# A change to a kernel

A Trainium2 kernel in raw Bass. Each change is traced through the code before it is run; then its result is given, and at the end why.

## The inputs

From the reference program:

~~~python
D_MODEL = 2048
BATCH = 1
SEQ = 256
DEPTH = 2
N_A = (DEPTH + 1) // 2
N_B = DEPTH - N_A
D_RNN = D_MODEL
LRU_BLOCK = 256
N_BLK = D_RNN // LRU_BLOCK
CONV_W = 4
LRU_C = 8.0
N_HEADS = D_MODEL // 128
NOPE_D = 128
ROPE_D = 64
QK_D = NOPE_D + ROPE_D
V_D = 128
Q_LORA = 512
KV_LORA = 512
ROPE_THETA = 10000.0
Q_BLOCK = 128
D_FF = ((8 * D_MODEL // 3 + 255) // 256) * 256
NORM_EPS = 1e-6
kernel_name = "yoco_rglru_mla_hybrid"
_drawn_inputs = setup_inputs
def setup_inputs(seed: int = 0) -> dict:
    key = jax.random.key(seed)
    ks = jax.random.split(key, 32)
    f32 = jnp.float32
    def w(k, shape, fan_in):
        return jax.random.normal(k, shape, f32) * (fan_in ** -0.5)
    def gain(k, shape):
        return 1.0 + 0.02 * jax.random.normal(k, shape, f32)
    def bias(k, shape):
        return 0.02 * jax.random.normal(k, shape, f32)
    x = jax.random.normal(ks[0], (BATCH, SEQ, D_MODEL), f32)
    offset = jax.random.randint(ks[1], (BATCH, 1), 0, 1024, dtype=jnp.int32)
    positions = offset + jnp.arange(SEQ, dtype=jnp.int32)[None, :]
    u = jax.random.uniform(ks[2], (N_A, D_RNN), f32, minval=0.9, maxval=0.999)
    a0 = u ** (1.0 / LRU_C)
    lru_lambda = jnp.log(a0) - jnp.log1p(-a0)
    return {
        "x": x,
        "positions": positions,
        "norm_mix": gain(ks[3], (DEPTH, D_MODEL)),
        "norm_ffn": gain(ks[4], (DEPTH, D_MODEL)),
        "lru_w_in": w(ks[5], (N_A, D_MODEL, 2 * D_RNN), D_MODEL),
        "lru_b_in": bias(ks[6], (N_A, 2 * D_RNN)),
        "lru_conv_w": w(ks[7], (N_A, CONV_W, D_RNN), CONV_W),
        "lru_conv_b": bias(ks[8], (N_A, D_RNN)),
        "lru_w_gate": w(ks[9], (N_A, N_BLK, LRU_BLOCK, 2 * LRU_BLOCK), LRU_BLOCK),
        "lru_b_gate": bias(ks[10], (N_A, N_BLK, 2 * LRU_BLOCK)),
        "lru_lambda": lru_lambda,
        "lru_w_out": w(ks[11], (N_A, D_RNN, D_MODEL), D_RNN),
        "lru_b_out": bias(ks[12], (N_A, D_MODEL)),
        "kv_norm_in": gain(ks[13], (D_MODEL,)),
        "w_dkv": w(ks[14], (D_MODEL, KV_LORA + ROPE_D), D_MODEL),
        "kv_latent_norm": gain(ks[15], (KV_LORA,)),
        "w_ukv": w(ks[16], (KV_LORA, N_HEADS, NOPE_D + V_D), KV_LORA),
        "k_norm": gain(ks[17], (QK_D,)),
        "w_dq": w(ks[18], (N_B, D_MODEL, Q_LORA), D_MODEL),
        "q_latent_norm": gain(ks[19], (N_B, Q_LORA)),
        "w_uq": w(ks[20], (N_B, Q_LORA, N_HEADS, QK_D), Q_LORA),
        "q_norm": gain(ks[21], (N_B, QK_D)),
        "w_o": w(ks[22], (N_B, N_HEADS * V_D, D_MODEL), N_HEADS * V_D),
        "ffn_w_in": w(ks[23], (DEPTH, D_MODEL, 2 * D_FF), D_MODEL),
        "ffn_w_out": w(ks[24], (DEPTH, D_FF, D_MODEL), D_FF),
    }
def setup_inputs(seed=0):
    import zlib
    import numpy as np
    out = dict(_drawn_inputs(seed))
    spreads = {}
    factors = {'norm_mix': 4.633,
     'norm_ffn': 2.833,
     'lru_b_gate': 8.0,
     'kv_norm_in': 8.0,
     'kv_latent_norm': 8.0,
     'k_norm': 8.0,
     'q_latent_norm': 8.0,
     'q_norm': 8.0,
     'lru_b_out': 2.974}
    for name, (base, spread) in spreads.items():
        noise = np.random.default_rng([zlib.crc32(name.encode()), seed]).standard_normal(out[name].shape)
        drawn = base * np.exp(spread * noise) if base else spread * noise
        out[name] = __import__('jax').numpy.asarray(drawn.astype(out[name].dtype))
    for name, factor in factors.items():
        out[name] = (out[name] * factor).astype(out[name].dtype)
    return out
~~~

## The kernel

This version passes the check below. Parts that the changes do not touch are left out, as marked.

~~~python
from contextlib import ExitStack
import numpy as np
import concourse.bass as bass
from concourse import mybir
F32 = mybir.dt.float32
F32R = mybir.dt.float32r
I32 = mybir.dt.int32
ALU = mybir.AluOpType
ACT = mybir.ActivationFunctionType
AX = mybir.AxisListType
P = 128
SEQ = 256
NT = SEQ // P
D = 2048
KT = D // P
FF = 5632
W = 512
KC = 4
FB = FF // W
NB = D // W
HEADS, NOPE, ROPE, QK, VD = 16, 128, 64, 192, 128
PAIRS = HEADS // 2
KV_LORA = Q_LORA = 512
DKV = KV_LORA + ROPE
# ... lines 25 to 32 left out
C_LOUT = C_GEL + 16
# ... lines 34 to 37 left out
C_PAIR = C_DQ + 4
C_WO = C_PAIR + 2 * PAIRS
# ... lines 40 to 42 left out
DOWN_C = (C_LOUT, C_DOWN0, C_WO, C_DOWN1)
DOWN_G = (4, FB, 4, FB)
DOWN_G0 = (0, 4, 4 + FB, 8 + FB)
HI0 = {"x": 0, "lru": 16, 0: 80, 1: 96, "mix": 112, 2: 128}
LO0 = {"x": 0, 0: 16, 1: 32, "mix": 48, 2: 64}
G_MIX0, G_FFN0, G_KV, G_MIX1, G_FFN1, G_CKV, G_CQ, G_KN, G_QN = 0, 16, 32, 48, 64, 80, 84, 88, 89
ROWS_A = 90
B_IN, CONV_W, CONV_B = 0, 32, 96
# ... lines 51 to 56 stand in the diff
TWO_PI += (float(2 * np.pi - sum(TWO_PI)),)
PI_DOWN = 3.1415925
def build_program(nc, a, out):
    x, positions = a["x"], a["positions"]
    ctx = ExitStack()
    with ctx:
        def sb(name, shape, dt=F32, stack=ctx):
            return stack.enter_context(nc.sbuf_tensor(name, shape, dt))
        def sem(name):
            return ctx.enter_context(nc.semaphore(name))
# ... lines 67 to 75 stand in the diff
        mask = sb("mask", [P, 3 * P])
        cols = sb("cols", [P, 3, P])
# ... lines 78 to 82 left out
        with nc.sbuf_tensor("feat", [P, 4 * FB, SEQ], F32) as feat:
# ... lines 84 to 102 left out
        with ExitStack() as over:
# ... lines 104 to 110 left out
            posf = sb("posf", [P, NT], F32, over)
            sp = sb("sp", [P, 6, KT], F32, over)
# ... lines 113 to 118 stand in the diff
        gi = gtmp[:, :, :].rearrange("p t w -> p (t w)").rearrange("p (a b) -> p a b", a=4)
        probs = utmp[:, :, :].rearrange("p a b -> p (a b)")[:, 0:2 * 3 * P].rearrange("p (e k) -> p e k", e=2)
        sq = gtmp[:, :, :].rearrange("p t w -> p (t w)")[:, 0:NT * 2 * QK].rearrange("p (t e d) -> p t e d", t=NT, e=2)
        junk = utmp[:, :, :].rearrange("p a b -> p (a b)")[:, 0:2 * W].rearrange("p (t w) -> p t w", t=NT)
        ps = [ctx.enter_context(nc.psum_tensor(f"bank{i}", [P, W], F32)) for i in range(8)]
        SS_X, SS_D, SS_T, RS = 0, 2, 10, 12
# ... lines 125 to 133 left out
        raw_in = [sem(f"raw_in{s}") for s in range(4)]
        w_hi_done = sem("w_hi_done")
        w_lo_done = sem("w_lo_done")
        chunk_used = sem("chunk_used")
# ... lines 138 to 152 left out
        rstd_done = sem("rstd_done")
        ms_done = sem("ms_done")
        act_hi_done = sem("act_hi_done")
        act_lo_done = sem("act_lo_done")
# ... lines 157 to 182 left out
        h_sq = sem("h_sq")
        silu_done = sem("silu_done")
# ... lines 185 to 191 stand in the diff
        c_rstd = sem("c_rstd")
        c_norm = sem("c_norm")
# ... lines 194 to 245 left out
        VEC_A, VEC_ALL, ROPE_ALL = 16 * 9, 16 * len(vec_loads), 16 * len(rope_in_loads)
        @block.sync
# ... lines 248 to 257 stand in the diff
            for s in range(4):
                load(0, s, tile_rows(w_in, s * KC * P, D))
            for dst, src in vec_loads[9:]:
                sp_.dma_start(dst, src, allow_slow_non_contiguous=True).then_inc(vec_bc_in, 16)
# ... lines 262 to 265 left out
            for s in range(4):
                load(C_GATE // 4, s, tile_rows(gate_rows, s * KC * P, 0))
            with sp_.Fori(0, NB) as j:
                for s in range(4):
# ... lines 270 to 290 stand in the diff
            w_ukv = a["w_ukv"].rearrange("c h d -> c (h d)")
            w_uq = a["w_uq"][0].rearrange("c h d -> c (h d)")
# ... lines 293 to 299 stand in the diff
            up(a["ffn_w_in"][1], C_UP1)
            down(a["ffn_w_out"][1], C_DOWN1, FB)
            out_v = out[0].rearrange("(t p) d -> p t d", p=P)
            for b in range(NB):
                sp_.wait_ge(h_done, 3 * NB + b + 1)
                sp_.dma_start(out_v[:, :, b * W:(b + 1) * W], h[:, :, b * W:(b + 1) * W]).then_inc(stored, 16)
            sp_.wait_ge(stored, 16 * NB)
        def col(row_tile, c):
            return cols[:, row_tile, c:c + 1]
        def stat(c, n=1):
            return stats[:, c:c + n]
        gain = {"x": G_MIX0, 0: G_FFN0, 1: G_KV, "mix": G_MIX1, 2: G_FFN1}
        def hT_psum(b, q):
            return ps[2 * b + q // 2][:, (q % 2) * SEQ:(q % 2 + 1) * SEQ]
# ... lines 314 to 331 left out
        def gate_block_done(eng, n):
            if n % 2:
                eng.wait_ge(chunk_used, C_GATE + n // 2 + 1)
            else:
                eng.wait_ge(gate_half, n // 2 + 1)
        def source_ready(eng, d, g):
            if d == 0:
                eng.wait_ge(y_done, g + 1)
            elif d == 2:
                eng.wait_ge(o_done, 2 * g + 2)
# ... lines 342 to 354 stand in the diff
            def split(m, s, of_pair=False):
                if isinstance(m, int) and 4 * m + s >= CHUNKS:
                    return
                size = chunk_size(4 * m + s if isinstance(m, int) else s + (C_PAIR if of_pair else 0))
                act.wait_ge(raw_in[s], 16 * m + 16)
                if not (isinstance(m, int) and m == 0):
                    act.wait_ge(chunk_used, 4 * m + s - 3)
                A.activation(flat_chunk(w_hi, s, size), flat_chunk(raw, s, size), ACT.Copy).then_inc(w_hi_done, 1)
            def act_tiles(kind, b):
                if kind != "x":
                    act.wait_ge(hT_mm, kind * NB + b + 1)
                for q in range(4):
                    k = 4 * b + q
                    if kind == "x":
# ... lines 369 to 374 stand in the diff
            def squares(d, b):
# ... lines 376 to 382 left out
            def stationary(d, g, slot):
                source_ready(act, d, g)
                if not isinstance(g, int) or g >= 4:
                    act.wait_ge(chunk_used, 4 * g + (DOWN_C[d] - 4))
                elif d == 2:
                    act.wait_ge(chunk_used, DOWN_C[d] - (g == 0))
# ... lines 389 to 403 stand in the diff
                            squares(d, b)
                            if b >= 1:
                                act_tiles(d, b - 1)
                        split(g + (DOWN_C[d] // 4 + 1), b)
                if DOWN_G[d] > 4:
                    group(0, act_slot(1))
                    group(1, act_slot(2))
                    with act.Fori(0, (DOWN_G[d] - 3) // 2) as i:
                        for u in range(2):
                            group(2 * i + (2 + u), act_slot(3 + u))
                else:
                    for g in range(DOWN_G[d] - 1):
# ... lines 416 to 441 stand in the diff
            act.wait_ge(x_in[1], 16)
# ... lines 443 to 449 stand in the diff
                A.activation(act_hi[:, k, :], xT_psum(0, k), ACT.Copy,
                             scale=col(0, gain["x"] + k)).then_inc(act_hi_done, 1)
# ... lines 452 to 592 left out
            def pair(m, u, live=True, mid=True, old=True, first=False, last=False):
# ... lines 594 to 616 left out
                if mid:
                    act.wait_ge(t_mm, p)
                    A.activation(knT[:, :, :].rearrange("p e s -> p (e s)"), ps[4][:, :], ACT.Copy, scale=col(0, G_KN))
                    A.activation(qnT[:, :, :].rearrange("p e s -> p (e s)"), ps[5][:, :], ACT.Copy,
                                 scale=col(0, G_QN)).then_inc(t_act, 1)
# ... lines 622 to 655 left out
            down(3)
# ... lines 657 to 668 stand in the diff
                                              in1=act_hi[:, k, :].bitcast(F32), op0=ALU.mult, op1=ALU.subtract)
            def act_tiles(kind, b):
                for q in range(4):
                    k = 4 * b + q
                    if kind == "x":
                        dve.wait_ge(act_hi_done, k + 1)
                    elif q % 2 == 0:
# ... lines 676 to 681 stand in the diff
                dve.wait_ge(chunk_used, DOWN_C[d] + 4 * (DOWN_G[d] - 1) + b + 1)
# ... lines 683 to 688 left out
            def stationary(g, slot, n):
# ... lines 690 to 711 stand in the diff
                    with dve.Fori(0, (DOWN_G[d] - 3) // 2) as i:
# ... lines 713 to 718 left out
                if d < 3:
                    dve.wait_ge(h_sq, NB * (d + 1))
                    if d:
                        dve.wait_ge(rstd_done, d)
# ... lines 723 to 748 stand in the diff
                n_prep[0] += 1
# ... lines 750 to 752 left out
            V.tensor_tensor_reduce(xn[:, 0, :], h[:, 0, :], h[:, 0, :], 1.0, 0.0, ALU.mult, ALU.add,
                                   stat(SS_X)).then_inc(x_sq[0], 1)
# ... lines 755 to 765 left out
            def columns(r, n_rows):
                dve.wait_ge(cols_mm, r + 1)
                V.tensor_copy(cols[:, r, 0:n_rows], ps[3 + r][:, 0:n_rows]).then_inc(cols_done, 1)
            dve.wait_ge(ident_done, 1)
            dve.wait_ge(x_rstd, 1)
            V.tensor_scalar(diag[:, 0, :], ident[:, :], stat(RS), None, ALU.mult).then_inc(x_diag, 1)
            columns(0, ROWS_A)
            V.tensor_scalar(xn[:, 0, W:D], h[:, 0, W:D], stat(RS), None, ALU.mult).then_inc(xn_dve, 1)
            dve.wait_ge(x_rstd, 2)
            V.tensor_scalar(diag[:, 1, :], ident[:, :], stat(RS + 1), None, ALU.mult).then_inc(x_diag, 1)
            def first_split(kk):
                if kk < KC - 1:
# ... lines 778 to 784 stand in the diff
                lo_tile(k, xT_psum(0, k), col(0, gain["x"] + k)).then_inc(act_lo_done, 1)
# ... lines 786 to 801 left out
            def convolve(j):
                for w in (3, 2, 1, 0):
                    for q in range(4):
                        k = 4 * j + q
                        tap = col(1, CONV_W + KT * w + k)
                        src, dst = utmp[:, q, w:w + SEQ], feat[:, k, :]
# ... lines 808 to 817 left out
            for n in range(C_REC, C_GATE):
# ... lines 819 to 827 left out
                if n == 5:
                    dve.wait_ge(lam_exp, 1)
                    y, s1, s2, q1 = sp[:, 1, :], sp[:, 3, :], sp[:, 4, :], sp[:, 5, :]
# ... lines 831 to 1096 left out
        def _(pe):
            T = nc.tensor
            def products(outs, k, t_of, s, kk, c0, width, first, last):
                for t in range(NT):
                    hi, lo = (buf[:, k, t * P:(t + 1) * P] for buf in (act_hi, act_lo))
                    passes = ((hi, w_hi), (hi, w_lo), (lo, w_hi))
                    for n, (x_part, w_part) in enumerate(passes):
                        wp = t_of(w_part, s, kk)[:, c0:c0 + width]
# ... lines 1105 to 1111 stand in the diff
                    if kk == at and between:
                        between()
                    i = products(outs, k0 + kk, rows_of, s, kk, 0, width, first and kk == 0, last and kk == KC - 1)
                i.then_inc(chunk_used, 1)
            def transpose_h(d, b):
                pe.wait_ge(h_done, d * NB + b + 1)
                for q in range(4):
                    for t in range(NT):
# ... lines 1120 to 1138 stand in the diff
                        pe.wait_ge(q_norm, PAIRS)
                    elif d == 2 and b == 2:
# ... lines 1141 to 1157 stand in the diff
                    with pe.Fori(0, (DOWN_G[d] - 3) // 2) as i:
                        for u in range(2):
                            group(2 * i + (2 + u), act_slot(2 + u))
                else:
# ... lines 1162 to 1193 stand in the diff
            def transpose_x(b):
                if b == 0:
                    pe.wait_ge(x_diag, 2)
                else:
                    pe.wait_ge(act_lo_done, 4 * b)
# ... lines 1199 to 1212 left out
            transpose_x(0)
            def lru_tiles(idx, s, kks, move, first, last):
# ... lines 1215 to 1221 stand in the diff
                return i
            def in_tiles(idx, s, kks):
                return lru_tiles(idx, s, kks, lambda kk: (act_hi[:, 4 * s + kk, :], act_lo[:, 4 * s + kk, :]),
                                 s == 0 and kks[0] == 0, s == 3 and kks[-1] == 3)
            def in_block(idx, m):
                for s in range(4):
                    pe.wait_ge(w_lo_done, 4 * m + s + 1)
                    in_tiles(idx, s, range(4)).then_inc(chunk_used, 1)
# ... lines 1230 to 1395 left out
    result = run_bass_kernel_spmd(nc, [feeds], core_ids=[0])
    return result.results[0]["out"]
~~~

## The check

Each version is built for the chip and then run in the instruction-level simulator with its race detector on. The run must end, and the outputs must be finite and agree with the reference within bounds. A version can fail by a data race, a semaphore race, a deadlock, NaN or inf, wrong values, a read of memory that it has not written, or a refusal by the build. The simulator fills memory that was never written with NaN and refuses most reads of bytes that still belong to an earlier tile.

## Change 1, to the kernel above

~~~diff
--- before.py
+++ after.py
@@ -51,6 +51,12 @@
 ROWS_B = 112
 B_GATE, LAM = 0, 32
 ROWS_C = 48
+LO_TILES = 18
+LO_AT = (0, 10, 6, 14)
+SIDE_AT = 12
+S_UNITS = (2, 4, 6)
+FIRST_ORDER = (2, 0, 1, 3)
+S_BLOCKS = FB - 1
 def act_slot(g):
     return 4 * g if g < 2 else 8 + 4 * (g % 2)
 TWO_PI = (6.28125, float(np.floor((2 * np.pi - 6.28125) * 2 ** 20) / 2 ** 20))
@@ -67,9 +73,19 @@
         h = sb("h", [P, NT, D])
         act_hi = sb("act_hi", [P, KT, SEQ], F32R)
         act_lo = sb("act_lo", [P, KT, SEQ], F32R)
-        raw = sb("raw", [P, 4, KC, W])
-        w_hi = sb("w_hi", [P, 4, KC, W], F32R)
-        w_lo = sb("w_lo", [P, 4, KC, W], F32R)
+        with nc.sbuf_tensor("raw", [P, 4, KC, W], F32) as raw_t:
+            pass
+        raw_lo_t = sb("raw_lo", [P, 4, KC, W], F32R)
+        w_hi_t = sb("w_hi", [P, 4, KC, W], F32R)
+        with nc.sbuf_tensor("t_raw", [P, LO_TILES, W], F32) as t_raw:
+            pass
+        w_lo_t = sb("w_lo", [P, LO_TILES, W], F32R)
+        raw, raw_lo, w_hi = ([t[:, s, :, :] for s in range(4)] for t in (raw_t, raw_lo_t, w_hi_t))
+        w_lo = [w_lo_t[:, LO_AT[s]:LO_AT[s] + KC, :] for s in range(4)]
+        def side_tiles(t, r):
+            return t[:, SIDE_AT + 3 * r:SIDE_AT + 3 * r + 3, :].rearrange("p a n -> p (a n)").rearrange(
+                "p (j r c) -> p j r c", j=3, r=4)
+        s_hi, s_lo = side_tiles(w_lo_t, 0), side_tiles(w_lo_t, 1)
         gtmp = sb("gtmp", [P, NT, W])
         utmp = sb("utmp", [P, 4, 260])
         ident = sb("ident", [P, P])
@@ -113,6 +129,9 @@
             diag = sb("diag", [P, NT, P], F32, over)
         feat = sb("feat_all", [P, 4 * FB, SEQ])
         flat = feat[:, :, :].rearrange("p a b -> p (a b)")
+        side_a = feat[:, 32:38, :].rearrange("p (j k) s -> p j k s", j=3)
+        side = feat[:, 38:44, :].rearrange("p a s -> p (a s)").rearrange("p (j r c) -> p j r c", j=3, r=4)
+        mix = utmp[:, :, :].rearrange("p a b -> p (a b)")[:, 0:2 * W].rearrange("p (t w) -> p t w", t=NT)
         xn = flat[:, 0:NT * D].rearrange("p (t d) -> p t d", t=NT)
         ckr = flat[:, 0:NT * DKV].rearrange("p (t d) -> p t d", t=NT)
         cq = flat[:, 5 * SEQ:5 * SEQ + NT * Q_LORA].rearrange("p (t d) -> p t d", t=NT)
@@ -185,7 +204,18 @@
         g_done = sem("g_done")
         gT_mm = sem("gT_mm")
         gT_act = sem("gT_act")
-        gT_dve = sem("gT_dve")
+        side_copied = sem("side_copied")
+        side_done = sem("side_done")
+        u_side = sem("u_side")
+        side_hi = sem("side_hi")
+        side_lo = sem("side_lo")
+        t_sum = sem("t_sum")
+        sum_hi = sem("sum_hi")
+        p1_done = sem("p1_done")
+        u_step = sem("u_step")
+        u_done = sem("u_done")
+        c_gate = sem("c_gate")
+        r_done = sem("r_done")
         ckr_done = sem("ckr_done")
         c_sq = sem("c_sq")
         cq_sq = sem("cq_sq")
@@ -248,10 +278,10 @@
         def _(sp_):
             for t in range(NT):
                 sp_.dma_start(h[:, t, :], x[0, t * P:(t + 1) * P, :]).then_inc(x_in[t], 16)
-            def load(m, s, src, dst=None):
+            def load(m, s, src, dst=None, in_place=False):
                 if not (isinstance(m, int) and m == 0):
-                    sp_.wait_ge(w_lo_done, 4 * m + s - 3)
-                sp_.dma_start(raw[:, s, :, :] if dst is None else dst, src).then_inc(raw_in[s], 16)
+                    sp_.wait_ge(chunk_used if in_place else w_lo_done, 4 * m + s - 3)
+                sp_.dma_start(raw[s] if dst is None else dst, src).then_inc(raw_in[s], 16)
             def tile_rows(w, r, c, width=W):
                 return w[r:r + KC * P, :].rearrange("(k p) n -> p k n", p=P)[:, :, bass.ds(c, width)]
             w_in = a["lru_w_in"][0]
@@ -270,21 +300,29 @@
                     load(j + C_GEL // 4, s, tile_rows(w_in, s * KC * P, j * W))
             def down(w, c0, groups):
                 by_group = w.rearrange("(g k p) n -> p g k n", k=KC, p=P)
-                with sp_.Fori(0, groups) as g:
+                if groups == FB:
+                    for n, b in enumerate(FIRST_ORDER):
+                        load(c0 // 4, n, by_group[:, 0, :, b * W:(b + 1) * W], in_place=True)
+                with sp_.Fori(int(groups == FB), groups) as g:
                     for b in range(NB):
                         src = by_group[:, bass.ds(g, 1), :, b * W:(b + 1) * W]
                         load(g + c0 // 4, b, src.rearrange("p g k n -> p (g k) n"))
             def up(w, c0):
-                with sp_.Fori(0, FB) as i:
-                    for c in range(8):
-                        col = i * W + (c // 4) * FF
-                        load(2 * i + (c0 // 4 + c // 4), c % 4, tile_rows(w, (c % 4) * KC * P, col))
+                by_half = w.rearrange("(k p) (f n) -> p f k n", p=P, f=2)
+                def unit(i, u, at, in_place):
+                    load(2 * i + ((c0 + u) // 4), u % 4, by_half[:, :, 2 * u:2 * u + 2, at],
+                         raw[u % 4].rearrange("p (f k) n -> p f k n", f=2), in_place)
+                for u in range(8):
+                    unit(0, u, slice(0, W), u >= 4)
+                with sp_.Fori(1, FB) as i:
+                    for u in range(8):
+                        unit(i, u, bass.ds(i * W, W), True)
             down(a["lru_w_out"][0], C_LOUT, 4)
             up(a["ffn_w_in"][0], C_UP0)
             down(a["ffn_w_out"][0], C_DOWN0, FB)
             for j in range(8):
                 src = a["w_dkv"][2 * j * P:(2 * j + 2) * P, :].rearrange("(k p) n -> p k n", p=P)
-                dst = raw[:, j % 4, :, :].rearrange("p k n -> p (k n)")[:, 0:2 * DKV]
+                dst = raw[j % 4].rearrange("p k n -> p (k n)")[:, 0:2 * DKV]
                 load((C_DKV + j) // 4, j % 4, src, dst.rearrange("p (k n) -> p k n", k=2))
             for s in range(4):
                 load(C_DQ // 4, s, tile_rows(a["w_dq"][0], s * KC * P, 0))
@@ -293,7 +331,7 @@
             with sp_.Fori(0, PAIRS // 2) as i:
                 for u in range(2):
                     load(i + C_PAIR // 4, 2 * u, tile_rows(w_ukv, 0, i * (2 * W) + u * W))
-                    dst = raw[:, 2 * u + 1, :, :].rearrange("p k n -> p (k n)")[:, 0:KC * 2 * QK]
+                    dst = raw[2 * u + 1].rearrange("p k n -> p (k n)")[:, 0:KC * 2 * QK]
                     load(i + C_PAIR // 4, 2 * u + 1, tile_rows(w_uq, 0, i * (4 * QK) + u * 2 * QK, 2 * QK),
                          dst.rearrange("p (k n) -> p k n", k=KC))
             down(a["w_o"][0], C_WO, 4)
@@ -342,13 +380,22 @@
             else:
                 f0 = FB * (d // 2)
                 eng.wait_ge(gT_act, g + (f0 + 1))
-                eng.wait_ge(gT_dve, g + (f0 + 1))
         def chunk_size(n):
             if C_DKV <= n < C_DQ:
                 return 2 * DKV
             return KC * 2 * QK if C_PAIR <= n < C_WO and n % 2 else KC * W
         def flat_chunk(buf, s, size):
-            return buf[:, s, :, :].rearrange("p k n -> p (k n)")[:, 0:size]
+            return buf[s].rearrange("p k n -> p (k n)")[:, 0:size]
+        def is_sum(i, u):
+            return u in S_UNITS and not (isinstance(i, int) and i in (0, FB))
+        def unit_no(f, i, u):
+            return 3 * i + (3 * (S_BLOCKS * f - 1) + S_UNITS.index(u))
+        def banks_of(odd):
+            return (ps[4:8], ps[0:4]) if odd else (ps[0:4], ps[4:8])
+        def sum_tiles(t, s):
+            return t[:, LO_AT[s]:LO_AT[s] + 3, :]
+        def sum_hi_tiles(s):
+            return w_lo_t[:, LO_AT[s] + 3:LO_AT[s] + 6, :]
         @block.scalar
         def _(act):
             A = nc.scalar
@@ -369,6 +416,11 @@
                         act.wait_ge(xT_mm, k + 1)
                     A.activation(act_hi[:, k, :], xT_psum(b, q) if kind == "x" else hT_psum(b, q), ACT.Copy,
                                  scale=col(0, gain[kind] + k)).then_inc(act_hi_done, 1)
+                    if kind in (0, 2) and b and q == 1:
+                        for n in range(2):
+                            i = A.activation(side_a[:, b - 1, n, :], hT_psum(b, n), ACT.Copy,
+                                             scale=col(0, gain[kind] + 4 * b + n))
+                        i.then_inc(side_copied, 1)
                     if kind == 1 and q % 2:
                         A.activation(feat[:, k - 1:k + 1, :].rearrange("p a b -> p (a b)"), ps[2 * b + q // 2][:, :],
                                      ACT.Copy).then_inc(hT_copied, 1)
@@ -389,15 +441,28 @@
                 else:
                     act.wait_ge(chunk_used, DOWN_C[d] - 3 + g)
                 A.activation(act_hi[:, slot:slot + 4, :], feat[:, bass.ds(4 * g, 4), :], ACT.Copy).then_inc(st_hi, 1)
-            def gT_out(i, n):
+            def gT_out(i, n, banks):
                 act.wait_ge(gT_mm, n)
-                A.activation(feat[:, bass.ds(4 * i, 2), :], ps[4][:, :].rearrange("p (a b) -> p a b", a=2),
-                             ACT.Copy).then_inc(gT_act, 1)
+                for a, bank in enumerate(banks):
+                    e = A.activation(feat[:, bass.ds(4 * i + 2 * a, 2), :],
+                                     bank[:, :].rearrange("p (a b) -> p a b", a=2), ACT.Copy)
+                e.then_inc(gT_act, 1)
+            def split_sums(m, s, q):
+                act.wait_ge(raw_in[s], 16 * m + 16)
+                act.wait_ge(chunk_used, 4 * m + s - 3)
+                A.activation(w_hi[s][:, 0:2, :], raw[s][:, 0:2, :], ACT.Copy)
+                A.activation(w_hi[s][:, 3, :], raw[s][:, 3, :], ACT.Copy)
+                act.wait_ge(t_sum, 3 * q + 1)
+                A.activation(sum_hi_tiles(s)[:, 0:2, :], sum_tiles(t_raw, s)[:, 0:2, :], ACT.Copy).then_inc(sum_hi, 1)
+                act.wait_ge(t_sum, 3 * q + 2)
+                A.activation(w_hi[s][:, 2, :], raw[s][:, 2, :], ACT.Copy).then_inc(sum_hi, 1)
+                act.wait_ge(t_sum, 3 * q + 3)
+                A.activation(sum_hi_tiles(s)[:, 2, :], sum_tiles(t_raw, s)[:, 2, :], ACT.Copy).then_inc(w_hi_done, 1)
             def down(d):
                 def group(g, slot_next, last=False):
                     for b in range(NB):
-                        if b == 0 and isinstance(g, int) and g == 0 and d in (1, 3):
-                            gT_out(FB - 1, FB * (d // 2) + FB)
+                        if b == 1 and isinstance(g, int) and g == 0 and d in (1, 3):
+                            gT_out(FB - 1, FB * (d // 2) + FB, ps[6:8])
                         if b == 0 and not last:
                             stationary(d, g + 1, slot_next)
                         if last and d < 3:
@@ -416,26 +481,47 @@
                         group(g, act_slot(g + 1))
                 group(DOWN_G[d] - 1, None, last=True)
             def up(f, c0, d):
-                def body(i, first):
-                    for c in range(8):
-                        if c == 1 and first:
-                            act_tiles(d, 3)
-                        if c == 0 and not first:
-                            gT_out(i - 1, i + FB * f)
-                        if c == 3:
-                            act.wait_ge(chunk_used, 8 * i + (c0 + 4))
-                            if first:
-                                act.wait_ge(rstd_done, d + 1)
+                def silu(t, src):
+                    return A.activation(gtmp[:, t, :], src, ACT.Silu, scale=stat(RS + 2 * (d + 1) + t))
+                def following(i, u):
+                    i, u = i + u // 4, (u + 4) % 8
+                    if is_sum(i, u):
+                        split_sums(2 * i + ((c0 + u) // 4), u % 4, unit_no(f, i, u))
+                    else:
+                        split(2 * i + ((c0 + u) // 4), u % 4)
+                def body(i, odd):
+                    result, shared = banks_of(odd)
+                    for u in range(8):
+                        if u == 0:
+                            gT_out(i - 1, i + FB * f, shared[0:2])
+                        if u == 6:
+                            act.wait_ge(chunk_used, 8 * i + (c0 + 7))
+                            A.activation(gtmp[:, 0, :], shared[0][:, :], ACT.Copy).then_inc(p1_done, 1)
+                        if u == 7:
                             for t in range(NT):
-                                k = A.activation(gtmp[:, t, :], ps[t][:, :], ACT.Silu,
-                                                 scale=stat(RS + 2 * (d + 1) + t))
+                                act.wait_ge(c_gate, 2 * i + (2 * S_BLOCKS * f - 1 + t))
+                                k = silu(t, gtmp[:, t, :])
                             k.then_inc(silu_done, 1)
-                        split(2 * i + ((c0 + c + 4) // 4), c % 4)
-                        if c == 5 and isinstance(i, int) and i == FB - 1:
+                        following(i, u)
+                        if u == 5 and isinstance(i, int) and i == FB - 1:
                             stationary(d + 1, 0, act_slot(0))
-                body(0, True)
-                with act.Fori(1, FB - 1) as i:
-                    body(i, False)
+                for u in range(8):
+                    if u == 1:
+                        act_tiles(d, 3)
+                    if u == 3:
+                        act.wait_ge(side_done, f + 1)
+                        A.activation(s_hi, side, ACT.Copy).then_inc(side_hi, 1)
+                    if u == 7:
+                        act.wait_ge(chunk_used, c0 + 8)
+                        act.wait_ge(rstd_done, d + 1)
+                        for t in range(NT):
+                            k = silu(t, ps[2 * t][:, :])
+                        k.then_inc(silu_done, 1)
+                    following(0, u)
+                with act.Fori(0, S_BLOCKS // 2 - 1) as j:
+                    body(2 * j + 1, True)
+                    body(2 * j + 2, False)
+                body(FB - 2, True)
                 body(FB - 1, False)
             for dst, src in vec_loads[:9]:
                 act.dma_start(dst, src, allow_slow_non_contiguous=True).then_inc(vec_in, 16)
@@ -443,7 +529,7 @@
             A.activation(xn[:, 1, :], h[:, 1, :], ACT.Square, accum_out=stat(SS_X + 1)).then_inc(x_sq[1], 1)
             def first_split(kk):
                 act.wait_ge(raw_in[0], 16)
-                A.activation(w_hi[:, 0, kk, :], raw[:, 0, kk, :],
+                A.activation(w_hi[0][:, kk, :], raw[0][:, kk, :],
                              ACT.Copy).then_inc(w_hi_done if kk == KC - 1 else w0_hi, 1)
             def first_tile(k):
                 act.wait_ge(xT_mm, k + 1)
@@ -657,12 +743,12 @@
         @block.vector
         def _(dve):
             V = nc.vector
-            def split(m, s, of_pair=False):
+            def split(m, s, of_pair=False, to=w_lo):
                 if isinstance(m, int) and 4 * m + s >= CHUNKS:
                     return
                 size = chunk_size(4 * m + s if isinstance(m, int) else s + (C_PAIR if of_pair else 0))
                 dve.wait_ge(w_hi_done, 4 * m + s + 1)
-                V.tensor_tensor(flat_chunk(w_lo, s, size), flat_chunk(raw, s, size),
+                V.tensor_tensor(flat_chunk(to, s, size), flat_chunk(raw, s, size),
                                 flat_chunk(w_hi, s, size).bitcast(F32), ALU.subtract).then_inc(w_lo_done, 1)
             def lo_tile(k, src, g):
                 return V.scalar_tensor_tensor(out=act_lo[:, k, :], in0=src, scalar=g,
@@ -676,6 +762,8 @@
                         dve.wait_ge(act_hi_done, HI0[kind] + k + 2)
                         if kind == 1:
                             dve.wait_ge(hT_copied, k // 2 + 1)
+                        elif b and q == 0:
+                            dve.wait_ge(side_copied, 3 * (kind // 2) + b)
                     lo_tile(k, xT_psum(b, q) if kind == "x" else hT_psum(b, q),
                             col(0, gain[kind] + k)).then_inc(act_lo_done, 1)
             def update(d, b):
@@ -690,22 +778,37 @@
                 dve.wait_ge(st_hi, n)
                 V.tensor_tensor(act_lo[:, slot:slot + 4, :], feat[:, bass.ds(4 * g, 4), :],
                                 act_hi[:, slot:slot + 4, :].bitcast(F32), ALU.subtract).then_inc(st_lo, 1)
-            def gT_out(i, n):
-                dve.wait_ge(gT_mm, n)
-                V.tensor_copy(feat[:, bass.ds(4 * i + 2, 2), :],
-                              ps[5][:, :].rearrange("p (a b) -> p a b", a=2)).then_inc(gT_dve, 1)
+            def sums(m, s, q):
+                dve.wait_ge(raw_in[s], 16 * m + 16)
+                dve.wait_ge(chunk_used, 4 * m + s - 3)
+                t13, t4 = sum_tiles(t_raw, s)[:, 0:2, :], sum_tiles(t_raw, s)[:, 2, :]
+                V.tensor_tensor(t13[:, 0, :], raw[s][:, 0, :], raw[s][:, 2, :], ALU.add)
+                V.tensor_tensor(t13[:, 1, :], raw[s][:, 2, :], raw[s][:, 3, :], ALU.add).then_inc(t_sum, 1)
+                dve.wait_ge(t_sum, 3 * q + 1)
+                V.tensor_tensor(raw[s][:, 2, :], t13[:, 0, :], raw[s][:, 3, :], ALU.add).then_inc(t_sum, 1)
+                dve.wait_ge(t_sum, 3 * q + 2)
+                V.tensor_tensor(t4, raw[s][:, 2, :], raw[s][:, 1, :], ALU.add).then_inc(t_sum, 1)
+            def split_sums(m, s, q):
+                dve.wait_ge(sum_hi, 2 * q + 1)
+                V.tensor_tensor(sum_tiles(w_lo_t, s)[:, 0:2, :], sum_tiles(t_raw, s)[:, 0:2, :],
+                                sum_hi_tiles(s)[:, 0:2, :].bitcast(F32), ALU.subtract)
+                dve.wait_ge(sum_hi, 2 * q + 2)
+                dve.wait_ge(t_sum, 3 * q + 3)
+                V.tensor_tensor(flat_chunk(raw_lo, s, KC * W), flat_chunk(raw, s, KC * W),
+                                flat_chunk(w_hi, s, KC * W).bitcast(F32), ALU.subtract)
+                dve.wait_ge(w_hi_done, 4 * m + s + 1)
+                V.tensor_tensor(sum_tiles(w_lo_t, s)[:, 2, :], sum_tiles(t_raw, s)[:, 2, :],
+                                sum_hi_tiles(s)[:, 2, :].bitcast(F32), ALU.subtract).then_inc(w_lo_done, 1)
             def down(d):
                 def group(g, slot_next, last=False):
                     for b in range(NB):
-                        if b == 0 and isinstance(g, int) and g == 0 and d in (1, 3):
-                            gT_out(FB - 1, FB * (d // 2) + FB)
                         if b == 0 and not last:
                             stationary(g + 1, slot_next, g + (DOWN_G0[d] + 2))
                         if last:
                             update(d, b)
                             if d < 3 and b >= 1:
                                 act_tiles(d, b - 1)
-                        split(g + (DOWN_C[d] // 4 + 1), b)
+                        split(g + (DOWN_C[d] // 4 + 1), b, to=raw_lo if last and d in (0, 2) else w_lo)
                 if DOWN_G[d] > 4:
                     group(0, act_slot(1))
                     group(1, act_slot(2))
@@ -723,26 +826,91 @@
                     V.tensor_reduce(stat(SS_T, 2), stat(SS_D, NT * NB).rearrange("p (t b) -> p t b", t=NT),
                                     AX.X, ALU.add).then_inc(ms_done, 1)
             def up(f, c0, d):
-                def body(i, first):
-                    for c in range(8):
-                        if c == 1 and first:
-                            act_tiles(d, 3)
-                        if c == 0 and not first:
-                            gT_out(i - 1, i + FB * f)
-                        if c == 7:
-                            dve.wait_ge(chunk_used, 8 * i + (c0 + 8))
-                            dve.wait_ge(silu_done, i + (FB * f + 1))
-                            for t in range(NT):
-                                k = V.scalar_tensor_tensor(out=gtmp[:, t, :], in0=ps[2 + t][:, :],
-                                                           scalar=stat(RS + 2 * (d + 1) + t), in1=gtmp[:, t, :],
-                                                           op0=ALU.mult, op1=ALU.mult)
-                            k.then_inc(g_done, 1)
-                        if c == 6 and isinstance(i, int) and i == FB - 1:
-                            stationary(0, act_slot(0), DOWN_G0[d + 1] + 1)
-                        split(2 * i + ((c0 + c + 4) // 4), c % 4)
-                body(0, True)
-                with dve.Fori(1, FB - 1) as i:
-                    body(i, False)
+                def gated(t, src):
+                    return V.scalar_tensor_tensor(out=gtmp[:, t, :], in0=src, scalar=stat(RS + 2 * (d + 1) + t),
+                                                  in1=gtmp[:, t, :], op0=ALU.mult, op1=ALU.mult)
+                def following(i, u):
+                    i, u = i + u // 4, (u + 4) % 8
+                    m, s = 2 * i + ((c0 + u) // 4), u % 4
+                    if isinstance(i, int) and i == FB:
+                        if u == 1:
+                            dve.wait_ge(chunk_used, c0 + 8 * FB - 1)
+                        split(m, s)
+                    elif is_sum(i, u):
+                        if u != S_UNITS[0]:
+                            sums(m, s, unit_no(f, i, u))
+                        split_sums(m, s, unit_no(f, i, u))
+                    else:
+                        split(m, s, to=raw_lo)
+                def shared_out(i, shared):
+                    n = 2 * i + (2 * S_BLOCKS * f - 2)
+                    dve.wait_ge(p1_done, i + S_BLOCKS * f)
+                    V.tensor_tensor(mix[:, 0, :], gtmp[:, 0, :], shared[2][:, :], ALU.add).then_inc(u_step, 1)
+                    dve.wait_ge(u_step, n + 1)
+                    V.tensor_tensor(gtmp[:, 1, :], mix[:, 0, :], shared[3][:, :], ALU.add).then_inc(u_step, 1)
+                    dve.wait_ge(u_step, n + 2)
+                    V.tensor_tensor(mix[:, 1, :], gtmp[:, 1, :], shared[1][:, :], ALU.add)
+                    V.tensor_tensor(mix[:, 0, :], mix[:, 0, :], shared[1][:, :], ALU.add).then_inc(u_done, 1)
+                    dve.wait_ge(u_done, i + (FB * f + 1))
+                def result_out(i, result):
+                    dve.wait_ge(chunk_used, 8 * i + (c0 + 8))
+                    for t in range(NT):
+                        V.tensor_tensor(gtmp[:, t, :], gtmp[:, t, :], result[2 * t][:, :], ALU.add).then_inc(c_gate, 1)
+                    for t in range(NT):
+                        k = V.tensor_tensor(mix[:, t, :], result[2 * t + 1][:, :], mix[:, t, :], ALU.subtract)
+                    k.then_inc(r_done, 1)
+                    dve.wait_ge(r_done, i + S_BLOCKS * f)
+                    dve.wait_ge(silu_done, i + (FB * f + 1))
+                    for t in range(NT):
+                        k = gated(t, mix[:, t, :])
+                    k.then_inc(g_done, 1)
+                def body(i, odd):
+                    result, shared = banks_of(odd)
+                    for u in range(8):
+                        if u == 6:
+                            shared_out(i, shared)
+                            if isinstance(i, int) and i == FB - 1:
+                                stationary(0, act_slot(0), DOWN_G0[d + 1] + 1)
+                            else:
+                                sums(2 * i + (c0 // 4 + 2), 2, unit_no(f, i + 1, 2))
+                            if not (isinstance(i, int) and i == FB - 1):
+                                continue
+                        if u == 7:
+                            result_out(i, result)
+                            if not (isinstance(i, int) and i == FB - 1):
+                                following(i, 6)
+                        following(i, u)
+                for u in range(8):
+                    if u == 1:
+                        act_tiles(d, 3)
+                    if u == 2:
+                        dve.wait_ge(side_copied, 3 * f + 3)
+                        a11, a21 = side_a[:, :, 0, 0:P], side_a[:, :, 0, P:SEQ]
+                        a12, a22 = side_a[:, :, 1, 0:P], side_a[:, :, 1, P:SEQ]
+                        V.tensor_tensor(side[:, :, 0, :], a22, a21, ALU.subtract).then_inc(u_side, 1)
+                        V.tensor_tensor(side[:, :, 2, :], a11, a21, ALU.subtract)
+                        dve.wait_ge(u_side, 2 * f + 1)
+                        V.scalar_tensor_tensor(out=side[:, :, 1, :], in0=side[:, :, 0, :], scalar=-1.0, in1=a11,
+                                               op0=ALU.mult, op1=ALU.subtract).then_inc(u_side, 1)
+                        dve.wait_ge(u_side, 2 * f + 2)
+                        V.tensor_tensor(side[:, :, 3, :], a12, side[:, :, 1, :], ALU.add).then_inc(side_done, 1)
+                    if u == 4:
+                        dve.wait_ge(side_hi, f + 1)
+                        V.tensor_tensor(s_lo, side, s_hi.bitcast(F32), ALU.subtract).then_inc(side_lo, 1)
+                    if u == 6:
+                        sums(c0 // 4 + 2, 2, unit_no(f, 1, 2))
+                        continue
+                    if u == 7:
+                        dve.wait_ge(chunk_used, c0 + 8)
+                        dve.wait_ge(silu_done, FB * f + 1)
+                        gated(0, ps[1][:, :]).then_inc(u_done, 1)
+                        gated(1, ps[3][:, :]).then_inc(g_done, 1)
+                        following(0, 6)
+                    following(0, u)
+                with dve.Fori(0, S_BLOCKS // 2 - 1) as j:
+                    body(2 * j + 1, True)
+                    body(2 * j + 2, False)
+                body(FB - 2, True)
                 body(FB - 1, False)
             n_prep = [0]
             def step(ins):
@@ -778,7 +946,7 @@
                     dve.wait_ge(w0_hi, kk + 1)
                 else:
                     dve.wait_ge(w_hi_done, 1)
-                V.tensor_tensor(w_lo[:, 0, kk, :], raw[:, 0, kk, :], w_hi[:, 0, kk, :].bitcast(F32),
+                V.tensor_tensor(w_lo[0][:, kk, :], raw[0][:, kk, :], w_hi[0][:, kk, :].bitcast(F32),
                                 ALU.subtract).then_inc(w_lo_done if kk == KC - 1 else w0_lo, 1)
             def first_tile(k):
                 dve.wait_ge(act_hi_done, k + 1)
@@ -1105,7 +1273,7 @@
                         i = T.matmul(outs[t], x_part, wp, start=first and n == 0, stop=last and n == 2)
                 return i
             def chunk_rows(buf, s, kk):
-                return buf[:, s, kk, :]
+                return buf[s][:, kk, :]
             def chunk(m, s, outs, k0, first, last, width=W, rows_of=chunk_rows, between=None, at=2):
                 pe.wait_ge(w_lo_done, 4 * m + s + 1)
                 for kk in range(KC):
@@ -1120,19 +1288,19 @@
                         k = 4 * b + q
                         i = T.transpose(hT_psum(b, q)[:, t * P:(t + 1) * P], h[:, t, k * P:(k + 1) * P], ident[:, :])
                 i.then_inc(hT_mm, 1)
-            def down_block(d, g, slot, b, first=False, last=False, between=None):
-                if b == 0:
+            def down_block(d, g, slot, b, first=False, last=False, between=None, n=None):
+                n = b if n is None else n
+                if n == 0:
                     pe.wait_ge(st_lo, g + (DOWN_G0[d] + 1))
                 if first:
                     if d == 0:
                         pe.wait_ge(act_hi_done, HI0[0] - 4 * (b < 2))
-                    elif d in (1, 3) and b == 0:
-                        pe.wait_ge(silu_done, FB * (d // 2 + 1))
-                    elif d in (1, 3) and b == 1:
-                        pe.wait_ge(g_done, FB * (d // 2 + 1))
                     elif d in (1, 3) and b == 2:
+                        pe.wait_ge(u_done, FB * (d // 2 + 1))
+                    elif d in (1, 3) and b < 2:
+                        pe.wait_ge(r_done, S_BLOCKS * (d // 2 + 1))
+                    elif d in (1, 3):
                         pe.wait_ge(gT_act, FB * (d // 2 + 1))
-                        pe.wait_ge(gT_dve, FB * (d // 2 + 1))
                     elif d == 2 and b == 0:
                         pe.wait_ge(v_done, PAIRS)
                     elif d == 2 and b == 1:
@@ -1141,17 +1309,20 @@
                         pe.wait_ge(s_max, 2 * PAIRS)
                     elif d == 2 and b == 3:
                         pe.wait_ge(o_done, PAIRS)
-                chunk(g + DOWN_C[d] // 4, b, (ps[2 * b][:, :], ps[2 * b + 1][:, :]), slot, first, last,
+                chunk(g + DOWN_C[d] // 4, n, (ps[2 * b][:, :], ps[2 * b + 1][:, :]), slot, first, last,
                       between=between)
-                if first and b == 0 and d in (1, 3):
-                    transpose_g(FB * (d // 2) + FB)
+                if first and n == 1 and d in (1, 3):
+                    transpose_g(FB * (d // 2) + FB, ps[6:8])
                 if last and d < 3 and b >= 1:
                     transpose_h(d, b - 1)
             def down(d):
                 def group(g, slot, first=False, last=False):
                     for b in range(NB):
                         down_block(d, g, slot, b, first, last)
-                if d != 2:
+                if d in (1, 3):
+                    for n, b in enumerate(FIRST_ORDER):
+                        down_block(d, 0, act_slot(0), b, first=True, n=n)
+                elif d == 0:
                     group(0, act_slot(0), first=True)
                 if DOWN_G[d] > 4:
                     group(1, act_slot(1))
@@ -1162,32 +1333,70 @@
                     for g in range(1, DOWN_G[d] - 1):
                         group(g, act_slot(g))
                 group(DOWN_G[d] - 1, act_slot(DOWN_G[d] - 1), last=True)
-            def transpose_g(n):
+            def transpose_g(n, banks):
                 pe.wait_ge(g_done, n)
                 for q in range(4):
                     for t in range(NT):
-                        i = T.transpose(ps[4 + q // 2][:, (q % 2) * SEQ + t * P:(q % 2) * SEQ + (t + 1) * P],
+                        i = T.transpose(banks[q // 2][:, (q % 2) * SEQ + t * P:(q % 2) * SEQ + (t + 1) * P],
                                         gtmp[:, t, q * P:(q + 1) * P], ident[:, :])
                 i.then_inc(gT_mm, 1)
+            def product(bank, x, w, first, last):
+                for n, (x_part, w_part) in enumerate(((x[0], w[0]), (x[0], w[1]), (x[1], w[0]))):
+                    i = T.matmul(bank[:, :], x_part, w_part, start=first and n == 0, stop=last and n == 2)
+                return i
+            def x_tile(k, t):
+                return tuple(buf[:, k, t * P:(t + 1) * P] for buf in (act_hi, act_lo))
+            def plain_unit(u, result, first, last, ks=(0, 1)):
+                s = u % 4
+                for kk in ks:
+                    for t in range(NT):
+                        for half in range(2):
+                            w = tuple(buf[s][:, 2 * half + kk, :] for buf in (w_hi, raw_lo))
+                            i = product(result[2 * t + half], x_tile(2 * u + kk, t), w, first and kk == 0,
+                                        last and kk == 1)
+                return i
+            def sum_unit(u, result, shared, gT_needed):
+                s, j, first, last = u % 4, S_UNITS.index(u), u == S_UNITS[0], u == S_UNITS[-1]
+                own = [tuple(buf[s][:, n, :] for buf in (w_hi, raw_lo)) for n in range(4)]
+                t1, t3, t4 = ((sum_hi_tiles(s)[:, n, :], sum_tiles(w_lo_t, s)[:, n, :]) for n in range(3))
+                s1, s2, s3, s4 = ((s_hi[:, j, r, :], s_lo[:, j, r, :]) for r in range(4))
+                b11, b21, t2, b22 = own
+                product(result[0], x_tile(2 * u + 1, 0), b21, False, False)
+                product(result[2], x_tile(2 * u + 1, 1), t4, False, False)
+                product(result[1], s4, b22, False, False)
+                product(shared[2], s2, t2, first, last)
+                product(shared[3], s3, t3, first, last)
+                if first:
+                    pe.wait_ge(gT_act, gT_needed)
+                product(shared[0], x_tile(2 * u, 0), b11, first, last)
+                return product(shared[1], s1, t1, first, last)
             def up(f, c0, d):
-                def body(i, first):
-                    for c in range(8):
-                        if first and c < 4:
-                            pe.wait_ge(act_lo_done, LO0[d] + 4 * (c + 1))
-                        if c == 0 and not first:
-                            pe.wait_ge(silu_done, i + FB * f)
-                        if c == 4 and not first:
-                            pe.wait_ge(g_done, i + FB * f)
-                        bank = 2 * (c // 4)
-                        chunk(2 * i + ((c0 + c) // 4), c % 4, (ps[bank][:, :], ps[bank + 1][:, :]), 4 * (c % 4),
-                              c % 4 == 0, c % 4 == 3)
-                        if c == 1 and first:
-                            transpose_h(d, 3)
-                        if c == 0 and not first:
-                            transpose_g(i + FB * f)
-                body(0, True)
-                with pe.Fori(1, FB) as i:
-                    body(i, False)
+                def body(i, odd):
+                    result, shared = banks_of(odd)
+                    for u in range(8):
+                        if u == 0:
+                            pe.wait_ge(u_done, i + FB * f)
+                        if u == S_UNITS[0]:
+                            pe.wait_ge(side_lo, f + 1)
+                        pe.wait_ge(w_lo_done, 8 * i + (c0 + u + 1))
+                        if u in S_UNITS:
+                            e = sum_unit(u, result, shared, i + FB * f)
+                        elif u == 1:
+                            plain_unit(u, result, False, False, (0,))
+                            transpose_g(i + FB * f, shared[0:2])
+                            e = plain_unit(u, result, False, False, (1,))
+                        else:
+                            e = plain_unit(u, result, u == 0, u == 7)
+                        e.then_inc(chunk_used, 1)
+                for u in range(8):
+                    pe.wait_ge(act_lo_done, LO0[d] + max(8, 2 * u + 2))
+                    pe.wait_ge(w_lo_done, c0 + u + 1)
+                    plain_unit(u, ps[0:4], u == 0, u == 7).then_inc(chunk_used, 1)
+                    if u == 1:
+                        transpose_h(d, 3)
+                with pe.Fori(0, S_BLOCKS // 2) as j:
+                    body(2 * j + 1, True)
+                    body(2 * j + 2, False)
             def columns(r, n_rows):
                 T.transpose(ps[3 + r][:, 0:n_rows], rows[0:n_rows, r, :],
                             ident[0:n_rows, 0:n_rows]).then_inc(cols_mm, 1)
@@ -1215,7 +1424,7 @@
                 for kk in kks:
                     x_hi, x_lo = move(kk)
                     for q in range(4):
-                        wh, wl = (buf[:, s, kk, q * P:(q + 1) * P] for buf in (w_hi, w_lo))
+                        wh, wl = (buf[s][:, kk, q * P:(q + 1) * P] for buf in (w_hi, w_lo))
                         for n, (w_part, x_part) in enumerate(((wh, x_hi), (wh, x_lo), (wl, x_hi))):
                             i = T.matmul(lru_bank(idx, q), w_part, x_part, start=first and kk == kks[0] and n == 0,
                                          stop=last and kk == kks[-1] and n == 2)
~~~

### Trace

1. Hunks in order.
- Constants: LO_TILES 18, LO_AT, SIDE_AT, S_UNITS (2,4,6), S_BLOCKS 10.
- Buffers: `raw`/`raw_lo` share bytes, `t_raw`/`w_lo` share bytes, and `w_lo` grows by two tiles. `side_a`, `side` and `mix` are views of `feat` and `utmp`.
- Semaphores: `gT_dve` goes, twelve arrive.
- Sync: `in_place` loads wait on `chunk_used`; `up` loads two k tiles of both halves per unit.
- ACT: side copies, `split_sums`, a four-tile `gT_out`, new `up`.
- DVE: `sums`, `split_sums`, side combinations, `shared_out`, `result_out`.
- PE: FIRST_ORDER, seven-product units, alternating bank halves.
- Remaining hunks: indexing of lists of slots.

2. Does it fit? Bytes per partition: h, act_hi, act_lo 49152; raw and w_hi 65536; w_lo 36864; gtmp 4096; utmp 4160; ident, mask, cols 3584; feat_all 45056. The sum is 208448 of about 212,800, leaving about 4,400 for tensors in left-out lines such as `stats`. The `over` tensors are released before `feat_all`. Those lines cannot be totalled, so a small risk stays.

3. Is the algebra right? The load gives tiles 0..3 = B11, B21, B12, B22. `sums` makes T1=B11+B12, T3=B12+B22, T2=B11+B12+B22 (into tile 2) and T4=T2+B21. The side forms are S1=A22-A21, S3=A11-A21, S2=-S1-A11, S4=A12+S2.
- C11 = A11B11 + A12B21.
- C21: A11B11+S2T2+S3T3 = A21B11-A22(B11+B12+B22), and adding A22T4 gives A21B11+A22B21.
- C12: S4B22 minus (A11B11+S2T2+S1T1), where the bracket is (A21-A22)B22-A11(B12+B22), gives A12B22+A11B12.
- C22: 0 minus (-A22B22-A21B12).

All four match `result_out`, including the sign of `result[2 * t + 1] - mix`.

4. Does an in-place load overwrite live bytes? Up units 0..3 replace chunks of the last down group, which were split into `w_lo`, so `w_lo_done` suffices. Units 4..7 follow in-place units 0..3 and wait `chunk_used >= 4m+s-3`, exactly the use of chunk n-4. Later blocks do the same. Down group 0 is loaded with `in_place=True` after units 4..7 of block 10; group 1 follows group 0, split to `w_lo`. DVE uses `raw_lo` for the last group of d=0 and d=2, matching up units 0..3.

5. Do the 18 tiles collide? Slot 0 sums hold 0-5, slot 2 sums 6-11, side 12-17. Plain `w_lo` slots are 0-3, 10-13, 6-9, 14-17. `s_hi` is written after `side_done`, which depends on the fourth `hT_mm`, issued by PE after unit 1; matmuls complete in order, so the old group is spent. At the end, `w_lo[1]` covers 10,11 (unit 6) and 12,13 (side); DVE waits `chunk_used >= c0 + 87`, which is unit 6 of block 10, the last reader of both. Slot 0 waits for unit 4 through `w_hi_done`; slots 2 and 3 come after that `c0 + 87` wait in DVE order.

6. Is the sum preparation ordered? For q=0: T1,T3 raise `t_sum` to 1; DVE waits 1, overwrites raw tile 2 and raises it to 2; waits 2, makes T4, 3. ACT reads T1,T3 after 1, tile 2 after 2, T4 after 3. DVE overwrites `t_raw[0:2]` after `sum_hi` 1, and raw after `sum_hi` 2, when every ACT read of raw has finished. T4 is overwritten only after `w_hi_done`. `unit_no` gives 0,1,2 for block 1, 27..29 for block 10, 30 for f=1. The Trainium skill's VectorE page warns that a DVE read-after-write needs a semaphore, and these waits are it.

7. Do the side copies collide with DVE in PSUM? ACT copies both halves of `ps[2b]` after q=1. DVE at q==0 waits `act_hi_done` and `side_copied >= 3*(kind//2)+b` before reading `ps[2b]`. Later q=2 reads use `ps[2b+1]`, held by `act_hi_done`. `side` entries 0 and 1 each raise `u_side` before their dependent reads; entry 2 is covered by in-order `side_done`.

8. Banks. Block 0 uses 0-3, block 1 result 4-7 with shared 0-3, block 10 result 0-3 with shared 4-7. PE u=0 of block i waits `u_done >= i+11f`, the previous shared banks read out. Transposes into shared[0:2] wait `g_done`, after all four previous result banks were read; shared[2:4] are written later still. Shared[0] and shared[1] wait for `gT_act`. Start flags: result at u=0, kk=0; shared at unit 2. ACT reads only shared[0] while PE runs unit 7 on result banks; DVE starts after `p1_done`.

9. Are gtmp and mix safe? For block 1, f=0: n=0; `u_step` 1 guards mix 0, 2 guards gtmp 1, `u_done` 2 guards both mix halves. `c_gate` waits are 1 and 2; block 10 gives 19 and 20, and f=1 block 1 gives 21 and 22. `r_done` 1 precedes `gated`. The ACT write of gtmp 0 follows its own `gT_mm` wait, so the transposes have read it.

10. Can it deadlock? At ACT u=6 `split_sums` needs `t_sum`, which DVE raises right after `shared_out`, before `result_out`. `result_out` needs `silu_done`; ACT reaches it after `split_sums`, which never waits for DVE's own split. DVE then finishes unit 2. ACT blocks in `gT_out` until PE u=1, whose chunks were prepared in the previous block. In block 10, DVE at u=5 waits for PE unit 6, prepared at u=2. No cycle appears.

11. Down group 0: order 2,0,1,3. b=2 uses banks 4,5 after `u_done`; b=0,1 use 0-3 after `r_done`; the last transposes after n=1 go into 6,7, read out before `u_done`; b=3 waits `gT_act`. ACT reaches `gT_out` at b=1 after a split needing only PE n=0. Refills of `act_hi`: slot 0 waits for c0+85, past units 0,1; slot 4 for c0+86, past 2,3; slot 8 for c0+87, past 4,5; slot 12 for all.

12. Views and types: `side` spans feat 38-43 and block 8 is the first gT write above 32, long after `s_lo`. `mix` needs 1024 of 1040 columns. Each new DVE op takes at most one PSUM input. Matmul operands are written through F32R names. Whether left-out lines index the slot lists properly cannot be seen.

13. Weighing: no fault was found. The riskiest new access is the reuse of tiles 10-13 at the end of `up`, closed by `dve.wait_ge(chunk_used, c0 + 8 * FB - 1)`. The remaining doubt is SBUF space and unseen lines. The forecast is that the version passes.

Verdict before the run: it passes the check (chance of passing: 83 in 100).

### Result

The version passed the check. It also gave the right result on a Trainium2 chip.

## Why change 1 passed

A near version read memory that it had not written, or went out of bounds:

~~~text
RuntimeError: Attempt to read data for sbuf tensor raw_lo (id: 10) accessed memory that's potentially conflicting with
  - raw (line 76, 
~~~

From that version to this one:

~~~diff
--- before.py
+++ after.py
@@ -809,5 +809,5 @@
                             if d < 3 and b >= 1:
                                 act_tiles(d, b - 1)
-                        split(g + (DOWN_C[d] // 4 + 1), b)
+                        split(g + (DOWN_C[d] // 4 + 1), b, to=raw_lo if last and d in (0, 2) else w_lo)
                 if DOWN_G[d] > 4:
                     group(0, act_slot(1))
~~~

The easiest place to break is the handover from `down` to `up`. `raw_lo` is allocated over the bytes of `raw`, whose context closes at once, so those bytes belong to `raw` until `raw_lo` is written. In its last group, `down(0)` or `down(2)` on VectorE already prepares the next section: chunks `g + (DOWN_C[d] // 4 + 1)`, slots 0 to 3, which are `up` units 0 to 3. TensorE multiplies them in `plain_unit` with `for buf in (w_hi, raw_lo)`. The low parts must therefore be in `raw_lo`, and `split(..., to=raw_lo if last and d in (0, 2) else w_lo)` puts them there.

The near version called `split` without `to`, so the default `w_lo` received them. `w_lo_done` still rose and the waits were met, but `raw_lo` held the loaded `raw` bytes. That fits the message, a read of `raw_lo` conflicting with `raw`; the reading instruction is not printed, and the first `plain_unit` after `down(0)` is the likely one.

The deciding rule comes from the code and the message: the simulator refuses most reads through one tensor of bytes last written through another. A semaphore count does not say which buffer was filled. On a chip the near version would likely use whole weights as low parts and give wrong values; not run.

The trace in hindsight. Step 4 decided it: it matched the last-group `raw_lo` destination with `up` units 0 to 3, though in one clause and without quoting `plain_unit` as the reader. The passing run settles the space doubt of step 2, whose printed tensors sum to 208448 bytes with about 4,400 left, and the doubt of step 12 about slot lists in unseen lines. Steps 2 and 12 both rested on left-out lines and said so.

To carry over. When a kernel gives one operand two possible homes, here `w_lo` and `raw_lo`, check at every section boundary that the split running ahead in the previous section writes the buffer the next section's matmuls name, because the shared semaphore counts either way.
